# A change to a kernel

A Trainium2 kernel in raw Bass. Each change is traced through the code before it is run; then its result is given, and at the end why.

## The inputs

From the reference program:

~~~python
D_MODEL = 1024
BATCH = 1
SEQ = 512
DEPTH = 2
DEC_BATCH = 1
DEC_SEQ = 64
PAST_LEN = 256
CHUNK = 64
Q_BLOCK = 128
N_EVEN = (DEPTH + 1) // 2
N_ODD = DEPTH // 2
DEEP_ALPHA = (2.0 * DEPTH) ** 0.25
DEEP_BETA = (8.0 * DEPTH) ** -0.25
EPS = 1e-6
D_FF = 2816
GDN_H = 4
GDN_DK = 128
GDN_DV = 128
GDN_CONV = 4
GDN_QKV = GDN_H * (2 * GDN_DK + GDN_DV)
MLA_H = 4
MLA_NOPE = 128
MLA_ROPE = 64
MLA_V = 128
MLA_Q_LORA = 256
MLA_KV_LORA = 128
MLA_SCALE = (MLA_NOPE + MLA_ROPE) ** -0.5
ROPE_THETA = 10000.0
OFF_Z = GDN_QKV
OFF_B = OFF_Z + GDN_H * GDN_DV
OFF_A = OFF_B + GDN_H
OFF_QA = OFF_A + GDN_H
OFF_KVA = OFF_QA + MLA_Q_LORA
IN_COLS = OFF_KVA + MLA_KV_LORA + MLA_ROPE
MIX_OUT = GDN_H * GDN_DV + MLA_H * MLA_V
S5_M = 16
S5_G = D_MODEL // S5_M
S5_P = 64
kernel_name = 'hybrid_streaming_gdn_mla_s5'
~~~

The reference program's inputs, by name, type and shape:

~~~text
x_prompt: float32 [1, 512, 1024]
x_sample: float32 [1, 64, 1024]
c_prompt: float32 [1, 1024]
c_sample: float32 [1, 1024]
cache_mla_latent: float32 [1, 1, 256, 128]
cache_mla_krope: float32 [1, 1, 256, 64]
state_gdn: float32 [1, 1, 4, 128, 128]
state_gdn_conv: float32 [1, 1, 3, 1536]
state_s5_re: float32 [1, 1, 64, 64]
state_s5_im: float32 [1, 1, 64, 64]
w_ada: float32 [2, 1024, 9216]
b_ada: float32 [2, 9216]
ln_g: float32 [2, 3, 1024]
ln_b: float32 [2, 3, 1024]
w_ff_in: float32 [2, 2, 1024, 5632]
w_ff_out: float32 [2, 2, 2816, 1024]
w_mix_in: float32 [1, 1024, 2504]
gdn_conv_w: float32 [1, 4, 1536]
gdn_a_log: float32 [1, 4]
gdn_dt_bias: float32 [1, 4]
gdn_norm_w: float32 [1, 128]
mla_q_norm: float32 [1, 256]
mla_w_q_b: float32 [1, 256, 768]
mla_kv_norm: float32 [1, 128]
mla_w_kv_b: float32 [1, 128, 1024]
w_mix_out: float32 [1, 1024, 1024]
s5_lambda_re: float32 [1, 64, 64]
s5_lambda_im: float32 [1, 64, 64]
s5_log_dt: float32 [1, 64]
s5_b_re: float32 [1, 64, 64, 16]
s5_b_im: float32 [1, 64, 64, 16]
s5_c_re: float32 [1, 64, 16, 64]
s5_c_im: float32 [1, 64, 16, 64]
s5_d: float32 [1, 1024]
s5_w_glu: float32 [1, 1024, 1024]
s5_w_out: float32 [1, 1024, 1024]
~~~

## The kernel

This version passes the check below. Parts that the changes do not touch are left out, as marked.

~~~python
from contextlib import ExitStack
import numpy as np
import concourse.bass as bass
from concourse import mybir
F32 = mybir.dt.float32
F32R = mybir.dt.float32r
ALU = mybir.AluOpType
ACT = mybir.ActivationFunctionType
AX = mybir.AxisListType
P = 128
D = 1024
KD = D // P
# ... lines 13 to 64 left out
N_CONST = 7 + 1
# ... lines 66 to 71 left out
        self.eng, self.sem, self.n = eng, sem, 0
# ... lines 73 to 76 left out
def trunk(nc, i, o):
    stack = ExitStack()
    sem = lambda name: stack.enter_context(nc.semaphore(name))
# ... lines 80 to 86 left out
        def __init__(self, at, end):
            self.at, self.end = at, end
        def __call__(self, name, shape, dt=F32):
            words = 1
            for s in shape[1:]:
                words *= s
            t = nc.alloc_sbuf_tensor_at(name, shape, dt, offset=self.at)
            self.at += -(-words * 4 // 32) * 32
            assert self.at <= self.end, (name, self.at, self.end)
            return t
    x = Region(X0, U0)("x", [P, KD, TOKENS])
    ru = Region(U0, A0)
    u_hi, u_lo = (ru(n, [P, KD, TOKENS], F32R) for n in ("u_hi", "u_lo"))
    ra = Region(A0, W0)
    h_hi, h_lo = (ra(n, [P, HS, TOKENS], F32R) for n in ("h_hi", "h_lo"))
    rw = Region(W0, E0)
    w_raw = rw("w_raw", [P, NS, BLOCK])
    w_lo = nc.alloc_sbuf_tensor_at("w_lo", [P, NS, BLOCK], F32R, offset=W0)
    w_hi = rw("w_hi", [P, NS, BLOCK], F32R)
    re = Region(E0, TOP)
    ident = re("ident", [P, P])
    mean_w = re("mean_w", [P, P])
    masks = re("masks", [P, 7, P])
    swap = re("swap", [P, 3, P])
    onecol = re("onecol", [P, 32])
    mod = re("mod", [P, 3 * NMOD, KD, 2])
    c_col = re("c_col", [P, KD, 2])
    b_ada = re("b_ada_sb", [P, 3 * NMOD, KD])
    u_scale, u_shift, res_gate = (re(n, [P, NMOD, KD, 2]) for n in ("u_scale", "u_shift", "res_gate"))
    ln_g, ln_b = (re(n, [P, NMOD, KD]) for n in ("ln_g_sb", "ln_b_sb"))
    cols = re("cols", [P, NCOLS])
    sqrt_table = re("sqrt_table", [P, 1])
    E1 = re.at
    rt = Region(E1, TOP)
    sg, hf = (rt(n, [P, 2, TOKENS]) for n in ("sg", "hf"))
    c_act = rt("c_act", [P, 2, D])
    ada_w = rt("ada_w", [P, 2, 2, D])
    ada_out = rt("ada_out", [P, 2, D])
    uf = nc.alloc_sbuf_tensor_at("uf", [P, KD, TOKENS], F32, offset=A0)
    u_f32 = nc.alloc_sbuf_tensor_at("u_f32", [P, KD, TOKENS], F32, offset=U0 + KD * TOKENS * 4)
    def ln_scratch(n, at):
        hi = A0 + at * TOKENS * 4
        lo = hi + HS * TOKENS * 4
        return (nc.alloc_sbuf_tensor_at(f"sq{n}", [P, SQ, HALF], F32, offset=hi),
                nc.alloc_sbuf_tensor_at(f"ln_std{n}", [P, 2, HALF], F32, offset=lo),
                nc.alloc_sbuf_tensor_at(f"ln_rstd{n}", [P, 2, HALF], F32, offset=lo + TOKENS * 4))
    ln_tail = ln_scratch("_tail", SEGS[1][1])
    ln_front = (nc.alloc_sbuf_tensor_at("sq_front", [P, SQ, HALF], F32, offset=A0),
                nc.alloc_sbuf_tensor_at("ln_std_front", [P, 2, HALF], F32, offset=A0 + 2 * TOKENS * 4),
                nc.alloc_sbuf_tensor_at("ln_rstd_front", [P, 2, HALF], F32, offset=A0 + 3 * TOKENS * 4))
    def ln_tiles(n):
        return ln_front if n == 4 else ln_tail
    sum_tail = nc.alloc_sbuf_tensor_at("sum_tail", [P, TOKENS], F32, offset=A0 + SEGS[1][1] * TOKENS * 4)
    sum_front = nc.alloc_sbuf_tensor_at("sum_front", [P, TOKENS], F32, offset=A0)
    def tile_sum(n):
        return sum_front if n == 4 else sum_tail
    ada_w0 = nc.alloc_sbuf_tensor_at("ada_w0", [P, KD, KD, P], F32, offset=U0)
    ada_w1 = nc.alloc_sbuf_tensor_at("ada_w1", [P, KD, D], F32, offset=A0)
    ps = nc.alloc_psum_tensor("ps", [P, 8, 512], F32)
    def pair(n, width=HALF):
        return ps[:, 2 * n:2 * n + 2, 0:width]
    s_in = sem("conditioning_loaded")
    s_in2 = sem("conditioning_loaded_again")
    s_cst = sem("constants_loaded")
# ... lines 151 to 156 stand in the diff
    s_mod0 = sem("first_modulation_row_summed")
    s_mod1 = sem("second_modulation_row_summed")
    s_raw = [sem(f"weight_block_loaded_{n}") for n in range(NS)]
    s_whi = sem("weight_hi_ready")
    s_wlo = sem("weight_lo_ready")
    s_blk = sem("block_product_done")
    s_bh = sem("first_half_product_done")
    s_ra = sem("first_half_residual_ready")
    s_evac = sem("block_banks_free")
    s_sg = sem("silu_ready")
    s_hh = sem("hidden_hi_ready")
    s_hl = sem("hidden_ready")
    s_ts = sem("ln_tile_sum_ready")
    s_mean = sem("ln_mean_ready")
    s_cen = sem("ln_centred")
    s_sq = sem("ln_square_ready")
    s_var = sem("ln_square_summed")
    s_std = sem("ln_std_ready")
    s_ri = sem("ln_reciprocal_ready")
    s_rs = sem("ln_reciprocal_spread")
    s_nrm = sem("ln_normed")
    s_uf = sem("u_prompt_modulated")
    s_us = sem("u_sample_modulated")
    s_sv = sem("u_scales_ready")
    s_uhi = sem("u_hi_ready")
    s_up = sem("u_ready")
    s_x = sem("x_ready")
    s_dve = sem("vector_step")
    s_act = sem("scalar_step")
    s_out = sem("outputs_stored")
    first = {}
    n = 0
    for name, count in STREAM:
        first[name] = n
        n += count
    n_blocks = n
    done = lambda name: first[name] + dict(STREAM)[name]
    WIDTH = []
# ... lines 195 to 203 stand in the diff
    def split_hi(act, g):
        if g >= n_blocks:
            return
        act.wait_ge(s_raw[g % NS], 16 * (g // NS + 1))
        act.activation(w_hi[:, g % NS, 0:WIDTH[g]], w_raw[:, g % NS, 0:WIDTH[g]], ACT.Copy).then_inc(s_whi, 1)
    def split_lo(dve, g):
        if g >= n_blocks:
            return
        dve.wait_ge(s_raw[g % NS], 16 * (g // NS + 1))
        dve.wait_ge(s_whi, g + 1)
        dve.tensor_tensor(w_lo[:, g % NS, 0:WIDTH[g]], w_raw[:, g % NS, 0:WIDTH[g]],
                          w_hi[:, g % NS, 0:WIDTH[g]].bitcast(F32), ALU.subtract).then_inc(s_wlo, 1)
    def three(pe, out, wh, wl, mh, ml, start, stop):
        m = None
        for n_, (w, mv) in enumerate(((wh, mh), (wh, ml), (wl, mh))):
            for a in range(2):
                m = pe.matmul(out[:, a, :], w, mv[:, a, :], start=start and n_ == 0, stop=stop and n_ == 2)
        return m
    def three_half(pe, out, wh, wl, mh, ml, start, stop):
        m = None
        for n_, (w, mv) in enumerate(((wh, mh), (wh, ml), (wl, mh))):
            m = pe.matmul(out, w, mv, start=start and n_ == 0, stop=stop and n_ == 2)
        return m
    def weights(g, tiles, kk):
        return [w[:, g % NS, 0:kk * tiles * P].rearrange("p (k m c) -> p k m c", k=kk, m=tiles) for w in (w_hi, w_lo)]
    def keep_warm(pe, bank_, count):
        w = w_hi[:, first["mla"] % NS, :]
        for _ in range(count):
            pe.matmul(ps[:, bank_, :], w[:, 0:P], w[:, P:P + 512], start=True, stop=True)
    def tile_of(t):
        return t if callable(t) else (lambda k: t[:, k, :])
    def product(pe, name, b, tiles, kk, mov_hi, mov_lo, ready=None):
        g, hi, lo = first[name] + b, tile_of(mov_hi), tile_of(mov_lo)
        wh, wl = weights(g, tiles, kk)
        pe.wait_ge(s_wlo, g + 1)
        if g >= 2:
            pe.wait_ge(s_evac, g - 1)
        for m_ in range(tiles):
            for k in range(kk):
                if ready is not None and m_ == 0:
                    ready(k)
                mm = three(pe, pair(2 * (b % 2) + m_), wh[:, k, m_, :], wl[:, k, m_, :],
                           halves(hi(k)), halves(lo(k)), k == 0, k == kk - 1)
        mm.then_inc(s_blk, 1)
    def half_step(pe, g, b, tiles, kk, hi, lo, a, k):
        wh, wl = weights(g, tiles, kk)
        for m_ in range(tiles):
            mm = three_half(pe, pair(2 * (b % 2) + m_)[:, a, :], wh[:, k, m_, :], wl[:, k, m_, :],
                            halves(hi(k))[:, a, :], halves(lo(k))[:, a, :], k == 0, k == kk - 1)
        return mm
    def head(pe, name, n):
        g, hi, lo = first[name], tile_of(u_hi), tile_of(u_lo)
        pe.wait_ge(s_wlo, g + 1)
        if n:
            pe.wait_ge(s_ra, 2 * n)
        for k in range(KD):
            wait_u_half(pe, n, 0, k)
            half_step(pe, g, 0, 2, KD, hi, lo, 0, k)
            if n and k == 1:
                late_mean(pe, n - 1, 1)
        if n:
            square_sums(pe, n - 1, 1)
        pe.wait_ge(s_wlo, g + 2)
        for k in range(KD):
            if n and k == 3:
                rstd_spread(pe, n - 1, 1)
            half_step(pe, g + 1, 1, 2, KD, hi, lo, 0, k)
        for b in range(2):
            for k in range(KD):
                if b == 0:
                    wait_u_half(pe, n, 1, k)
                mm = half_step(pe, g + b, b, 2, KD, hi, lo, 1, k)
            mm.then_inc(s_blk, 1)
    def tail(pe, name, n, kk, mov_hi, mov_lo):
        g, hi, lo = first[name] + KD - 2, tile_of(mov_hi), tile_of(mov_lo)
        for b in range(2):
            pe.wait_ge(s_wlo, g + b + 1)
            pe.wait_ge(s_evac, g + b - 1)
            if b:
                mean_of_sum(pe, n, 1)
            for k in range(kk):
                mm = half_step(pe, g + b, b, 1, kk, hi, lo, 0, k)
            mm.then_inc(s_bh, 1)
        mean_of_sum(pe, n, 0)
        squares = {5: (0,), 6: (1,), 7: (2,), 8: (3, 4), 9: (5,), 10: (6, 7)}
        for b in range(2):
            for k in range(kk):
                step = b * kk + k
                if step == 2:
                    late_mean(pe, n, 0)
                for t in squares.get(step, ()):
                    square_sum(pe, n, 0, t)
                if step == 14:
                    rstd_spread(pe, n, 0)
                mm = half_step(pe, g + b, b, 1, kk, hi, lo, 1, k)
            mm.then_inc(s_blk, 1)
    def out_tensor(pe, name, n, kk, mov_hi, mov_lo, ready=None):
        for b in range(KD - 2):
            product(pe, name, b, 1, kk, mov_hi, mov_lo, ready if b == 0 else None)
        tail(pe, name, n, kk, mov_hi, mov_lo)
# ... lines 304 to 310 stand in the diff
        for s, (j0, n) in enumerate(SEGS):
            name = f"in{f}{s}"
            if s == 0:
                head(pe, name, n_ln)
            for b in range(0 if s else 2, n):
                product(pe, name, b, 2, KD, u_hi, u_lo)
            h0 = FT * f + j0
            hidden = lambda k: pe.wait_ge(s_hl, h0 + (n - 2 if k == 0 else n)) if k in (0, n - 2) else None
            if s == 0:
                for b in range(KD):
                    product(pe, f"out{f}{s}", b, 1, n, h_hi, h_lo, hidden if b == 0 else None)
            else:
                out_tensor(pe, f"out{f}{s}", n_ln, n, h_hi, h_lo, hidden)
    def ffn_scalar(act, f):
        for s, (j0, n) in enumerate(SEGS):
            g0 = first[f"in{f}{s}"]
            for b in range(n):
                split_hi(act, g0 + b + 2)
                act.wait_ge(s_blk, g0 + b + 1)
                act.activation(halves(sg[:, b % 2, :]), pair(2 * (b % 2)), ACT.Silu).then_inc(s_sg, 1)
            g1 = first[f"out{f}{s}"]
            stages = s5_parameter_stages_scalar(act)[f"out{f}{s}"] if f == 2 else {}
            for b in range(KD if s == 0 else KD - 2):
                split_hi(act, g1 + b + 2)
                if b in stages:
                    stages[b]()
        ln_scalar(act, f"out{f}1", (0, 2, 3, 5)[f])
    def ffn_vector(dve, f):
        site = (0, 2, 3, 5)[f]
        stages = s5_parameter_stages_vector(dve) if f == 2 else {}
        for s, (j0, n) in enumerate(SEGS):
            g0, h0 = first[f"in{f}{s}"], FT * f + j0
            for b in range(n):
                split_lo(dve, g0 + b + 2)
                dve.wait_ge(s_sg, h0 + b + 1)
                dve.tensor_tensor(halves(hf[:, b % 2, :]), pair(2 * (b % 2) + 1), halves(sg[:, b % 2, :]),
                                  ALU.mult).then_inc(s_evac, 1)
                dve.wait_ge(s_evac, g0 + b + 1)
                dve.tensor_copy(h_hi[:, b, :], hf[:, b % 2, :]).then_inc(s_hh, 1)
                dve.wait_ge(s_hh, h0 + b + 1)
                dve.tensor_tensor(h_lo[:, b, :], hf[:, b % 2, :], h_hi[:, b, :].bitcast(F32),
                                  ALU.subtract).then_inc(s_hl, 1)
                dve.wait_ge(s_hl, h0 + b + 1)
                if (f, s) in ADA_IN:
                    ada_unit(dve, ADA_IN[f, s], b // 2, b % 2)
                if (f, s) == (2, 1):
                    stages["in21"][b]()
            if s == 0:
                gate_vector(dve, site)
                for b in range(KD):
                    split_lo(dve, first[f"out{f}0"] + b + 2)
                    residual(dve, f"out{f}0", site, b)
                    if f == 0:
                        ada_unit(dve, SEGS[0][1], b // 2, b % 2)
                    if f == 2 and b in stages["out20"]:
                        stages["out20"][b]()
        out_vector(dve, f"out{f}1", site, stages.get("out21", {}))
    def residual_part(dve, site, b, lo, hi, st):
        a = lo // HALF
        return dve.scalar_tensor_tensor(out=x[:, b, lo:hi], in0=pair(2 * (b % 2))[:, a, lo - a * HALF:hi - a * HALF],
                                        scalar=res_gate[:, site, b, st:st + 1], in1=x[:, b, lo:hi], op0=ALU.mult,
                                        op1=ALU.add)
    def residual(dve, name, site, b):
        dve.wait_ge(s_blk, first[name] + b + 1)
# ... lines 375 to 472 left out
        if a:
            eng.wait_ge(s_us, KD * n + k + 1)
    nth = lambda n: n - (n > 4)
    def u_gpsimd(pool, n):
        for a in range(2):
            for k in range(KD):
                pool.wait_ge(s_uhi, ln_count(nth(n), a, k))
                pool.tensor_tensor(half(u_lo, k, a), half(u_f32, k, a), half(u_hi, k, a).bitcast(F32),
                                   ALU.subtract).then_inc(s_up, 1)
    def sum_gpsimd(pool, n):
        for b in range(1, KD - 2):
            pool.wait_ge(s_evac, first[LN_NAMES[n]] + b + 1)
            if b >= 2:
                pool.wait_ge(s_ts, SUM_STEPS * n + b - 1)
            pool.tensor_tensor(tile_sum(n)[:, :], x[:, 0, :] if b == 1 else tile_sum(n)[:, :], x[:, b, :],
                               ALU.add).then_inc(s_ts, 1)
        pool.wait_ge(s_ra, 2 * n + 1)
        pool.wait_ge(s_ts, SUM_STEPS * n + SUM_STEPS - 1)
        pool.tensor_tensor(tile_sum(n)[:, 0:HALF], tile_sum(n)[:, 0:HALF], half(x, KD - 2, 0),
                           ALU.add).then_inc(s_ts, 1)
    def wait_u_half(eng, n, a, k):
        eng.wait_ge(s_up, ln_count(nth(n), a, k))
    def wait_u(eng, n):
        wait_u_half(eng, n, 1, KD - 1)
    def ln_vector(dve, name, n):
        g_next = done(name)
        ln_std, ln_rstd = ln_tiles(n)[1:]
        if n < NMOD - 1:
            scale_vector(dve, n + 1)
        dve.wait_ge(s_bh, 2 * n + 1)
        residual_part(dve, n, KD - 2, 0, HALF, 0).then_inc(s_ra, 1)
        dve.wait_ge(s_bh, 2 * n + 2)
        residual_part(dve, n, KD - 1, 0, HALF, 0).then_inc(s_ra, 1)
        for a in range(2):
            dve.wait_ge(s_mean, 2 * n + a + 1)
            for k in range(KD):
                dve.tensor_tensor(half(x, k, a), half(x, k, a), pair(1)[:, a, :], ALU.subtract).then_inc(s_cen, 1)
            split_lo(dve, g_next + a)
            dve.wait_ge(s_std, 2 * n + a + 1)
            dve.reciprocal(ln_rstd[:, a, 0:QW], ln_std[:, a, 0:QW]).then_inc(s_ri, 1)
            dve.wait_ge(s_sq, ln_count(n, a, KD - 1))
            dve.wait_ge(s_cen, ln_count(n, a, KD - 1))
            dve.wait_ge(s_rs, 2 * n + a + 1)
            for k in range(KD):
                if a == 0 and k == KD - 2:
                    for b in range(KD - 2, KD):
                        dve.wait_ge(s_blk, first[name] + b + 1)
                        residual_second_half(dve, n, b)
                dve.tensor_tensor(half(x, k, a), half(x, k, a), spread_rstd(a), ALU.mult).then_inc(s_nrm, 1)
                if a and n < NMOD - 1 and k:
                    u_sample(dve, n + 1, k - 1)
        if n == NMOD - 1:
            return
        u_sample(dve, n + 1, KD - 1)
        wait_modulated(dve, n + 1)
        dve.wait_ge(s_nrm, ln_count(n, 1, KD - 1))
        for k in range(KD):
            dve.tensor_scalar(x[:, k, :], x[:, k, :], ln_g[:, n, k:k + 1], ln_b[:, n, k:k + 1],
                              ALU.mult, ALU.add).then_inc(s_x, 1)
        dve.wait_ge(s_x, KD * (n + 1))
    def ada_product(dve, w, t, st, n):
        flat = mod[:, :, :, :].rearrange("p c k b -> p (c k) b")
        ts = slice(t, t + 1) if isinstance(t, int) else bass.ds(t, 1)
        return dve.scalar_tensor_tensor(out=ada_out[:, n % 2, :], in0=w, scalar=1.0, in1=c_act[:, st, :],
# ... lines 537 to 552 stand in the diff
            for r in range(2):
                if not fresh:
                    pool.wait_ge(s_ada_t, 8 * v + 4 * r - 4)
                t = KD + 4 * v + 2 * r
                ts = slice(t, t + 2) if isinstance(v, int) else bass.ds(t, 2)
                pool.dma_start(ada_w[:, r, :, :], i["w_ada"][:, ts, :]).then_inc(s_ada_w[r], 16)
        if part == 0:
            body(u0 // 2, u0 == 0)
            return
        with pool.Fori(u0 // 2 + 1, u1 // 2) as v:
            body(v)
    def ada_unit(dve, u0, i_, r):
        dve.wait_ge(s_ada_w[r], 16 * (u0 // 2 + 1) + 16 * i_)
        for n in range(4):
            done_ = 4 * (u0 + r) + n - 1 + 8 * i_
            if not isinstance(i_, int) or done_ > 0:
                dve.wait_ge(s_ada_t, done_)
# ... lines 570 to 576 stand in the diff
            for k in range(KD):
                mm = pe.matmul(ps[:, 0, 2 * m_:2 * m_ + 2], ada_w0[:, m_, k, :], c_col[:, k, :],
                               start=k == 0, stop=k == KD - 1)
        mm.then_inc(s_mod0, 1)
    def with_bias(dve, c, src):
        bias = b_ada[:, c, :].rearrange("p (k b) -> p k b", b=1).broadcast_to([P, KD, 2])
        return dve.tensor_tensor(mod[:, c, :, :], src, bias, ALU.add)
    def ada_vector_first(dve):
        dve.wait_ge(s_ada_c, 1)
        for t in range(KD):
            if t % 2 == 0:
                dve.wait_ge(s_w1[t // 2], 16)
            for st in range(2):
                n = 2 * t + st
                if n >= 2:
                    dve.wait_ge(s_mod1, n - 1)
                ada_product(dve, ada_w1[:, t, :], KD + t, st, n).then_inc(s_mod1, 1)
        dve.wait_ge(s_mod1, 2 * KD)
        dve.wait_ge(s_cst, 16 * N_CONST)
        dve.wait_ge(s_mod0, 1)
        with_bias(dve, 0, ps[:, 0, 0:2 * KD].rearrange("p (k b) -> p k b", b=2))
    def gate_vector(dve, n):
        dve.wait_ge(s_ada_t, 2 * KD * (3 * n + 1))
        chains["dve"].step(with_bias(dve, 3 * n + 2, mod[:, 3 * n + 2, :, :]))
        w = 1.0 if n % 3 == 1 else 0.5
        chains["dve"].step(dve.tensor_scalar(res_gate[:, n, :, :], mod[:, 3 * n + 2, :, :], 1.0, w / ALPHA,
                                             ALU.add, ALU.mult))
    def scale_vector(dve, n):
        link = chains["dve"].step
        shift, scale = mod[:, 3 * n, :, :], mod[:, 3 * n + 1, :, :]
        if n:
            dve.wait_ge(s_ada_t, 2 * KD * 3 * n)
            with_bias(dve, 3 * n, shift)
        link(with_bias(dve, 3 * n + 1, scale))
        if n == 0:
            dve.tensor_scalar(u_scale[:, 0, :, :], scale, 1.0, None, ALU.add)
            link(dve.tensor_copy(u_shift[:, 0, :, :], shift))
            dve.nop().then_inc(s_sv, 1)
            return
        g = ln_g[:, n - 1, :].rearrange("p (k b) -> p k b", b=1).broadcast_to([P, KD, 2])
        b = ln_b[:, n - 1, :].rearrange("p (k b) -> p k b", b=1).broadcast_to([P, KD, 2])
        link(dve.tensor_scalar(scale, scale, 1.0, None, ALU.add))
        dve.tensor_tensor(u_scale[:, n, :, :], scale, g, ALU.mult)
        link(dve.tensor_tensor(u_shift[:, n, :, :], scale, b, ALU.mult))
        dve.tensor_tensor(u_shift[:, n, :, :], u_shift[:, n, :, :], shift, ALU.add).then_inc(s_sv, 1)
    ra = Region(A0, W0)
    xp = ra("xp", [P, QT, PADW])
    zg = ra("zg", [P, HEADS, TOKENS])
    qa = ra("qa", [P, 2, TOKENS])
    KV0 = ra.at
    kvraw = ra("kvraw", [P, TOKENS])
    misc = ra("misc", [P, TOKENS])
    ckv = ra("ckv", [P, KPAD])
    RM0 = ra.at
    rows_b = Region(RM0, W0)
    rm, rn = (rows_b(n, [P, TOKENS]) for n in ("rm", "rn"))
    rd = Region(A0, A0 + 20480)
    kd = rd("kd", [P, 5 * HEADS, P])
    uv = rd("uv", [P, 5 * HEADS, P])
    rr = Region(A0 + 20480, A0 + QT * PADW * 4)
    rows, t1, gcum = (rr(n, [P, TOKENS]) for n in ("rows", "t1", "gcum"))
    rt2 = Region(E1, TOP)
    qkv = rt2("qkv", [P, QT, TOKENS])
    ctmp = rt2("ctmp", [P, 2, PADW])
# ... lines 641 to 700 left out
    s_ct = sem("frame_columns_turned")
    s_col = sem("frame_columns_ready")
# ... lines 703 to 726 left out
    def mix_sync(sp):
        stream_load(sp, "mix_in", lambda b: i["w_mix_in"][b, :, :])
        stream_load(sp, "mla", lambda b: (i["w_q_b"], i["w_kv_b"])[b])
        stream_load(sp, "mix_out", lambda b: i["w_mix_out"][b, :, :])
# ... lines 731 to 782 left out
    def mix_in_scalar(act):
        def evacuate(src, t):
            act.activation(xp[:, t:t + 1, 3:3 + HALF], src[:, 0:1, :], ACT.Copy)
            act.activation(xp[:, t:t + 1, 3 + HALF:3 + SEQ], src[:, 1:2, 0:SEQ - HALF], ACT.Copy)
            return act.activation(xp[:, t:t + 1, SEQ + 6:PADW], src[:, 1:2, SEQ - HALF:HALF], ACT.Copy)
        def conv_silu(t):
            act.wait_ge(s_conv, 4 * t + 4)
            act.activation(qkv[:, t, 0:SEQ], ctmp[:, t % 2, 0:SEQ], ACT.Silu)
            act.activation(qkv[:, t, SEQ:TOKENS], ctmp[:, t % 2, SEQ + 3:SEQ + 3 + DEC],
                           ACT.Silu).then_inc(s_qkv, 1)
# ... lines 793 to 983 left out
    def norms_vector(dve):
        dve.wait_ge(s_ct, 1)
        dve.tensor_copy(ctok[:, 0:4, :], ps[:, 0, :].rearrange("p (b c) -> p b c", b=4))
        dve.tensor_copy(ctok[0:64, 4, :], ps[0:64, 1, 0:P]).then_inc(s_col, 1)
        dve.wait_ge(s_ru, 10)
        dve.wait_ge(s_col, 1)
# ... lines 990 to 996 left out
    def bank(n_, rows_=P, width=P):
# ... lines 998 to 1007 left out
    def gdn_tensor(pe):
# ... lines 1009 to 1077 left out
        pe.wait_ge(s_col, 1)
# ... lines 1079 to 1100 left out
    def gdn_scalar(act):
# ... lines 1102 to 1116 left out
        act.wait_ge(s_col, 1)
# ... lines 1118 to 1300 left out
    def scan_scalar(act):
        act.activation(zg[:, :, :], zg[:, :, :], ACT.Silu).then_inc(s_zs, 1)
# ... lines 1303 to 1393 left out
    def mla_tensor(pe):
# ... lines 1395 to 1425 left out
        for n_, (w, src) in enumerate(((swap[:, 0, :], qr[:, 0, :]), (swap[:, 0, :], qr[:, 1, :]),
                                       (swap[0:64, 1, :], misc[0:64, :]), (swap[0:64, 2, :], misc[0:64, :]))):
            for a in range(2):
                mm = pe.matmul(pair(n_)[:, a, :], w, halves(src)[:, a, :], start=True, stop=True)
# ... lines 1430 to 1467 left out
    def mla_scalar(act):
# ... lines 1469 to 1485 left out
        for n in range(NU + 3):
# ... lines 1487 to 1493 left out
            if 2 <= n < NU + 2:
                u = n - 2
                h, q0, nq, k0, nk = UNITS[u]
                act.wait_ge(s_tp, u + 1)
                if u >= 2:
                    act.wait_ge(s_pv, u - 1)
                full = nk // P
                src = ps[:, 2 + u % 2, :].rearrange("p (t c) -> p t c", c=P)
                ins = act.activation(ppt[:, u % 2, 0:full, 0:nq], src[:, 0:full, 0:nq], ACT.Copy)
                if nk % P:
                    ins = act.activation(ppt[0:nk % P, u % 2, full, 0:nq], src[0:nk % P, full, 0:nq], ACT.Copy)
                ins.then_inc(s_pc, 1)
            if n >= 3 and n % 4 == 2:
                h, q0, nq, k0, nk = UNITS[n - 3]
                gi = (n - 3) // 4
                act.wait_ge(s_pv, n - 2)
                act.activation(u_hi[:, 4:8, q0:q0 + nq],
                               ps[:, 4 + gi % 2, 0:HEADS * nq].rearrange("p (h t) -> p h t", h=HEADS),
                               ACT.Copy).then_inc(s_oh, 1)
    def mla_vector(dve):
        link = chains["dve"].step
        split_lo(dve, g_mla + 2)
        split_lo(dve, g_mla + 3)
        dve.wait_ge(s_rope, 32)
        for j in range(2):
            dve.wait_ge(s_rp, j + 1)
            link(dve.tensor_tensor(halves(rtmp[:, :]), pair(j), halves(rope[:, 1, :]), ALU.mult))
            link(dve.tensor_tensor(qr[:, j, :], qr[:, j, :], rope[:, 0, :], ALU.mult))
            dve.tensor_tensor(qr[:, j, :], qr[:, j, :], rtmp[:, :], ALU.add).then_inc(s_kr, 1)
            dve.wait_ge(s_kr, j + 1)
        dve.wait_ge(s_rp, 4)
        link(dve.tensor_tensor(halves(kr[:, 0:TOKENS]), pair(2), halves(rope[:, 0, :]), ALU.mult))
        link(dve.tensor_tensor(halves(rtmp[:, :]), pair(3), halves(rope[:, 1, :]), ALU.mult))
        dve.tensor_tensor(kr[:, 0:TOKENS], kr[:, 0:TOKENS], rtmp[:, :], ALU.add).then_inc(s_kr, 1)
        for n in range(NU + 3):
            if n < NU:
                h, q0, nq, k0, nk = UNITS[n]
                dve.wait_ge(s_sc, n + 1)
                if q0 < SEQ:
                    link(dve.memset(score(n, CH, nk - CH, nk), -1e30))
                link(dve.tensor_reduce(sm[0:nq, 0, n:n + 1], score(n, nq, 0, nk), AX.X, ALU.max))
                dve.tensor_scalar(sm[0:nq, 1, n:n + 1], sm[0:nq, 0, n:n + 1], -MLA_SCALE, None,
                                  ALU.mult).then_inc(s_mx, 1)
            if 1 <= n <= NU:
                u = n - 1
                h, q0, nq, k0, nk = UNITS[u]
                dve.wait_ge(s_sx, u + 1)
                link(dve.reciprocal(sm[0:nq, 3, u:u + 1], sm[0:nq, 2, u:u + 1]))
                dve.tensor_scalar(pp[0:nq, u % 3, 0:nk], pp[0:nq, u % 3, 0:nk], sm[0:nq, 3, u:u + 1], None,
                                  ALU.mult).then_inc(s_pn, 1)
            if n >= 3 and n % 4 == 2:
                h, q0, nq, k0, nk = UNITS[n - 3]
                gi = (n - 3) // 4
                dve.wait_ge(s_oh, 4 + gi + 1)
                dve.tensor_tensor(u_lo[:, 4:8, q0:q0 + nq],
                                  ps[:, 4 + gi % 2, 0:HEADS * nq].rearrange("p (h t) -> p h t", h=HEADS),
                                  u_hi[:, 4:8, q0:q0 + nq].bitcast(F32), ALU.subtract).then_inc(s_ol, 1)
    def mix_tensor(pe):
        mix_in_tensor(pe)
        gdn_tensor(pe)
        scan_tensor(pe)
        mla_tensor(pe)
        pe.wait_ge(s_ol, 9)
        out_tensor(pe, "mix_out", 1, KD, u_hi, u_lo)
    def out_scalar(act, name, n):
# ... lines 1559 to 1565 stand in the diff
        mix_in_scalar(act)
        gdn_scalar(act)
        scan_scalar(act)
        onorm_scalar(act)
        mla_scalar(act)
        out_scalar(act, "mix_out", 1)
    def mix_vector(dve):
        dve.wait_ge(s_ada_t, 4 * UNITS0)
        mix_in_vector(dve)
        gdn_vector(dve)
        scan_vector(dve)
        onorm_vector(dve)
        mla_vector(dve)
        gate_vector(dve, 1)
        out_vector(dve, "mix_out", 1)
        dve.wait_ge(s_out, 96)
    rp = Region(U0, A0)
    rot = rp("rot", [P, 2, PAIRS, NC])
    rho = rp("rho", [P, PAIRS, NC])
    bp = rp("bp", [P, 2, PAIRS, 32])
    S_SLOT = (first["glu"] + 2) % NS
    u3 = nc.alloc_sbuf_tensor_at("u3", [P, 2, 8, P], F32, offset=W0 + S_SLOT * BLOCK * 4)
    y3 = nc.alloc_sbuf_tensor_at("y3", [P, 2, SUB, P], F32, offset=W0 + (NS + S_SLOT) * BLOCK * 4)
    SQ0 = A0 + SEGS[1][1] * TOKENS * 4
    u2 = Region(A0 + KD * TOKENS * 4, SQ0)("u2", [P, 2, 8, NC])
    rq = Region(A0 + HS * TOKENS * 4, SQ0 + HS * TOKENS * 4)
    eb = rq("eb", [P, 2, 2, 4, P])
    tz = [rq(f"tz{n}", [P, 8, P]) for n in range(2)]
    ta, tb = (rq(n, [P, 4, NC]) for n in ("ta", "tb"))
    rl = Region(SQ0 + HS * TOKENS * 4, W0)
    bz, zz = (rl(n, [P, 2, 4, NC]) for n in ("bz", "zz"))
    rs = Region(E1, E1 + 4 * TOKENS * 4)
    be = rs("be", [P, 2, 2, 4, P])
    rz = Region(E1 + 4 * TOKENS * 4, TOP)
    par = rz("par", [P, 5, PAIRS])
    sc = rz("sc", [P, 9, PAIRS])
    ah = rz("ah", [P, 2, PAIRS])
    steps = rz("steps", [P, 17 + NC])
    d_skip = rz("d_skip", [P, KD])
    d_diag = rz("d_diag", [P, KD, 16])
    bb = rz("bb", [P, 2, PAIRS, 16])
    MAT = 2 * 4 * (SUB + 1) * 16 * 4
    WM1 = rz.at
    pw = rz("pw", [P, 2, PAIRS, SUB + 1])
    c_par = rz("c_par", [P, 2, PAIRS, 16])
    pa, pb = (rz(n, [P, 4 * 9 * 16]) for n in ("pa", "pb"))
    WM0 = rz.at
    wm_new = rz("wm_new", [P, 2, 4, SUB + 1, 16])
    WM2 = rz.at
    rz.at += MAT
    be_new = nc.alloc_sbuf_tensor_at("be_new", [P, 2, 4, P], F32, offset=WM2)
    wm = [nc.alloc_sbuf_tensor_at(f"wm{n}", [P, 2, 4, SUB + 1, 16], F32, offset=at) for n, at in enumerate((WM0, WM1, WM2))]
    xx = rz("xx", [P, 2, 2, 4, NC + 1])
    fin = rz("fin", [P, 2, 2, PAIRS])
    LAG0 = (SUB - 1) * 16
    hst = rz("hst", [P, LAG0 + P])
    b_par = nc.alloc_sbuf_tensor_at("b_par", [P, 2, PAIRS, 16], F32, offset=WM0)
    ang = nc.alloc_sbuf_tensor_at("ang", [P, PAIRS * (SUB + 1)], F32, offset=WM2)
    rnd = nc.alloc_sbuf_tensor_at("rnd", [P, PAIRS * (SUB + 1)], F32, offset=WM2 + 1152)
    lag_rows = nc.dram_tensor("lag_rows", [KD, P, LAG0 + P], F32, kind="Internal").ap()
    end_matrices = nc.dram_tensor("end_matrices", [KD, P, 2, 4, P], F32, kind="Internal").ap()
    output_matrices = nc.dram_tensor("output_matrices", [KD, P, 2, 4, SUB + 1, 16], F32, kind="Internal").ap()
    s_par = sem("s5_parameters_loaded")
# ... lines 1629 to 1661 left out
    def s5_sync(sp):
        glu = lambda b: i["w_glu"][b, :, :]
        g0 = first["glu"]
        for b in range(4):
            if b == 2:
                for n in range(KD):
                    frame_matrix_load(sp, n)
                sp.wait_ge(s_y5, KD)
            g = g0 + b
            sp.wait_ge(s_blk, g - NS + 1)
            sp.dma_start(w_raw[:, g % NS, 0:WIDTH[g]], glu(b)).then_inc(s_raw[g % NS], 16)
        stream_load(sp, "s5_out", lambda b: i["w_s5_out"][b, :, :])
# ... lines 1674 to 1677 left out
    def frame_matrix_load(sp, n):
        sp.wait_ge(s_hc, n + 1)
        sp.dma_start(lag_rows[n, :, :], hst[:, :]).then_inc(s_hs, 16)
        sp.wait_ge(s_hs, 16 * (n + 1))
        if n >= 2:
            sp.wait_ge(s_yo, n - 1)
        for j in range(SUB):
            sp.dma_start(tz[n % 2][16 * j:16 * j + 16, :, :],
# ... lines 1686 to 1701 left out
    def s5_gpsimd(pool):
        pool.wait_ge(s_ada_t, 4 * ADA_UNITS)
        for dst, src in ((par[:, :, :], i["s5_par"]), (steps[:, :], i["steps"]), (b_par[:, :, :, :], i["s5_b"]),
                         (c_par[:, :, :, :], i["s5_c"]), (d_skip[:, :], i["s5_d"])):
            pool.dma_start(dst, src).then_inc(s_par, 16)
# ... lines 1707 to 2048 left out
            if n >= 1:
                pe.wait_ge(s_y3, n)
            for g in range(8):
                m = pe.matmul(ps[0:NC, 4 + g % 2, (g // 2) * P:(g // 2) * P + P], u2[:, r, g, :], tz[r][:, g, :],
                              start=g < 2, stop=False)
            m.then_inc(s_yo, 1)
        def state_output(u):
            r = u % 2
            pe.wait_ge(s_x5, u + 1)
            for q in range(4):
                for z in range(2):
                    for h in range(2):
                        rows_ = slice(64 * h, 64 * h + 64)
                        m = pe.matmul(ps[0:NC, 4 + h, q * P:q * P + P], xx[rows_, r, z, q, 0:NC],
                                      wm[u % 3][rows_, z, q, 1:SUB + 1, :].rearrange("p j c -> p (j c)"),
                                      start=False, stop=q == 3 and z == 1)
            m.then_inc(s_t4, 1)
        def output_turn(u):
            pe.wait_ge(s_y3, u + 1)
            if u >= 1:
                pe.wait_ge(s_yg, u)
            for s in range(SUB):
                m = pe.transpose(ps[:, 6 + s // 4, (s % 4) * NC:(s % 4) * NC + NC], y3[0:NC, u % 2, s, :],
                                 ident[0:NC, 0:NC])
            m.then_inc(s_y5, 1)
        pe.wait_ge(s_evac, first["glu"])
        end_matrix_turn(0)
        frames_turn(0)
        pe.wait_ge(s_bp, 4)
        regroup(0)
        lags(0)
        frames_turn(1)
        for n in range(KD):
            end_inputs(n)
            if n >= 1:
                state_output(n - 1)
            if n + 1 < KD:
                regroup(n + 1)
                lags(n + 1)
                end_matrix_turn(n + 1)
            if n >= 1:
                output_turn(n - 1)
            frame_output(n)
            if n + 2 < KD:
                frames_turn(n + 2)
        state_output(KD - 1)
        output_turn(KD - 1)
        product(pe, "glu", 0, 2, KD, u_hi, u_lo, lambda k: pe.wait_ge(s_yl, k + 1))
        for b in range(1, 4):
            product(pe, "glu", b, 2, KD, u_hi, u_lo)
        out_tensor(pe, "s5_out", 4, KD, glu_hi, lambda k: h_lo[:, k, :], lambda k: pe.wait_ge(s_gl, k + 1))
    constant_loads = [(ident[:, :], i["ident"]), (mean_w[:, :], i["mean_w"]), (onecol[:, :], i["onecol"]),
                      (b_ada[:, :, :], i["b_ada"]), (ln_g[:, :, :], i["ln_g"]), (ln_b[:, :, :], i["ln_b"]),
                      (cols[:, :], i["cols"])]
    chains = {}
    block = stack.enter_context(nc.Block())
    @block.sync
    def _(sp):
        ada_sync(sp)
        ffn_sync(sp, 0)
        mix_sync(sp)
        ffn_sync(sp, 1)
        ffn_sync(sp, 2)
        s5_sync(sp)
# ... lines 2113 to 2119 stand in the diff
        u_gpsimd(pool, 0)
        ada_load(pool, 0, UNITS0, 1)
        sum_gpsimd(pool, 0)
        u_gpsimd(pool, 1)
        mix_gpsimd(pool)
        pool.wait_ge(s_ol, 9)
        pool.dma_start(c_act[:, :, :], i["c"]).then_inc(s_in2, 16)
        ada_load(pool, UNITS0, ADA_IN[2, 0], 0)
        sum_gpsimd(pool, 1)
        u_gpsimd(pool, 2)
        ada_load(pool, UNITS0, ADA_IN[2, 0], 1)
        ada_load(pool, ADA_IN[2, 0], ADA_UNITS, 0)
        sum_gpsimd(pool, 2)
        u_gpsimd(pool, 3)
        ada_load(pool, ADA_IN[2, 0], ADA_UNITS, 1)
        s5_gpsimd(pool)
        sum_gpsimd(pool, 4)
        u_gpsimd(pool, 5)
        sum_gpsimd(pool, 5)
        for a in range(2):
            for k in range(KD):
                pool.wait_ge(s_x, KD * (NMOD - 1) + KD * a + k + 1)
                pool.dma_start(half(o["y"], k, a), half(x, k, a)).then_inc(s_out, 16)
        pool.wait_ge(s_out, 16 * (2 * KD + STORES))
# ... lines 2144 to 2153 stand in the diff
            u_scalar(act, 0, a)
        ffn_scalar(act, 0)
        mix_scalar(act)
        ffn_scalar(act, 1)
        ffn_scalar(act, 2)
        s5_scalar(act)
        ffn_scalar(act, 3)
    @block.vector
    def _(dve):
        chains["dve"] = Chain(dve, s_dve)
        chains["s5"] = Chain(dve, s_s5v)
        ada_vector_first(dve)
        scale_vector(dve, 0)
        for b in range(2):
            split_lo(dve, b)
        for k in range(KD):
            u_sample(dve, 0, k)
        ffn_vector(dve, 0)
        mix_vector(dve)
        dve.wait_ge(s_ada_c, 2)
        ffn_vector(dve, 1)
        ffn_vector(dve, 2)
        s5_vector(dve)
        ffn_vector(dve, 3)
    @block.tensor
    def _(pe):
        ada_tensor_first(pe)
        ffn_tensor(pe, 0)
        mix_tensor(pe)
        ffn_tensor(pe, 1)
        ffn_tensor(pe, 2)
        late_mean(pe, 3, 1)
        square_sums(pe, 3, 1)
        rstd_spread(pe, 3, 1)
        s5_tensor(pe)
        ffn_tensor(pe, 3)
        late_mean(pe, 5, 1)
        square_sums(pe, 5, 1)
        rstd_spread(pe, 5, 1)
    stack.close()
def mixer_layout(a, n, tiles):
    w = n["w_mix_in"][0]
    z = lambda c: np.zeros((D, c), np.float32)
    w = np.concatenate([w[:, 0:1536], w[:, 2312:2440], w[:, 2440:2504], w[:, 2048:2052], z(28), w[:, 2052:2056], z(28),
                        w[:, 2056:2312], w[:, 1536:2048]], axis=1)
    a["w_mix_in"] = tiles(w, 2, KD)
    qb = n["mla_w_q_b"][0].reshape(256, HEADS, 192)
    qb = np.concatenate([qb[:, :, 0:128].reshape(256, 512), qb[:, :, 128:].reshape(256, 256)], axis=1)
    a["w_q_b"] = tiles(qb, 6, 2)[0]
    kb = n["mla_w_kv_b"][0].reshape(128, HEADS, 256)
    a["w_kv_b"] = np.ascontiguousarray(np.concatenate([kb[:, :, 0:128].reshape(128, 512),
                                                       kb[:, :, 128:].reshape(128, 512)], axis=1))
    a["w_mix_out"] = tiles(n["w_mix_out"][0], 1, KD)
    a["conv_state"] = np.ascontiguousarray(n["state_gdn_conv"][0, 0].reshape(3, QT, P).transpose(2, 1, 0))
    a["gdn_state"] = np.ascontiguousarray(n["state_gdn"][0, 0].transpose(1, 0, 2))
    a["cache_latent"] = np.ascontiguousarray(n["cache_mla_latent"][0, 0].T)
    kt = n["cache_mla_krope"][0, 0].T
    a["cache_rope"] = np.concatenate([kt, kt])
    for k, src, per in (("w_glu", "s5_w_glu", 2), ("w_s5_out", "s5_w_out", 1)):
        a[k] = tiles(n[src][0], per, KD)
    two = lambda v: v.reshape(PAIRS, P, *v.shape[2:]).swapaxes(0, 1)
    a["s5_par"] = np.stack([two(v) for v in (n["s5_lambda_re"][0], n["s5_lambda_im"][0],
                                             np.repeat(n["s5_log_dt"][0][:, None], 64, axis=1),
                                             n["state_s5_re"][0, 0], n["state_s5_im"][0, 0])], axis=1)
# ... lines 2218 to 2271 left out
def kernel(**inputs):
# ... lines 2273 to 2285 left out
    a["c_col"] = feat(np.stack([n["c_prompt"][0], n["c_sample"][0]], axis=1))
# ... lines 2287 to 2295 left out
    for s, (j0, m) in enumerate(SEGS):
        a[f"w_out{s}"] = np.ascontiguousarray(w[:, :, :, j0:j0 + m]).reshape(4, KD, P, m * P)
# ... lines 2298 to 2306 left out
~~~

## The check

Each version is built for the chip and then run in the instruction-level simulator with its race detector on. The run must end, and the outputs must be finite and agree with the reference within bounds. A version can fail by a data race, a semaphore race, a deadlock, NaN or inf, wrong values, a read of memory that it has not written, or a refusal by the build. The simulator fills memory that was never written with NaN and refuses most reads of bytes that still belong to an earlier tile. The race detector takes semaphore waits and drains, with what follows from them, as order. Queue order serves between TensorE's matmuls and transposes, except in the row-tile case below; on another engine it does not order a compute instruction's write after an earlier compute instruction's read, whatever the distance. It also counts as data races, when nothing orders them, two engines on one PSUM bank and 32-partition quadrant, reads included; two matmuls from different row tiles of one tiling mode into one bank and quadrant; and two Pool instructions in which different Q7 cores both read or both write the same 16 partitions, the cores being counted from each operand's start partition. A wait on an engine's compute instruction covers its earlier compute instructions. Most reads of SBUF or PSUM bytes last written under another tensor's name are refused, padding included.

## Change 1, to the kernel above

~~~diff
--- before.py
+++ after.py
@@ -151,6 +151,8 @@
     s_w0 = [sem(f"first_modulation_weights_{n}") for n in range(4)]
     s_w1 = [sem(f"second_modulation_weights_{n}") for n in range(4)]
     s_ada_w = [sem(f"modulation_weights_{n}") for n in range(2)]
+    s_ccol = sem("conditioning_column_loaded")
+    s_colr = sem("conditioning_column_ready")
     s_ada_c = sem("conditioning_ready")
     s_late = sem("late_constants_loaded")
     s_ada_t = sem("modulation_tile_summed")
@@ -195,9 +197,11 @@
     for name, count in STREAM:
         w_ = (SEGS[int(name[-1])][1] * P if name[:3] == "out" else KD * P if name in ("mix_out", "s5_out") else BLOCK)
         WIDTH += [1536, 1024] if name == "mla" else [w_] * count
-    def stream_load(sp, name, src):
+    def stream_load(sp, name, src, behind_first=None):
         for b in range(dict(STREAM)[name]):
             g = first[name] + b
+            if b == 1 and behind_first:
+                behind_first()
             if g >= NS:
                 sp.wait_ge(s_blk, g - NS + 1)
             sp.dma_start(w_raw[:, g % NS, 0:WIDTH[g]], src(b)).then_inc(s_raw[g % NS], 16)
@@ -304,7 +308,7 @@
     def ffn_sync(sp, f):
         for s, (j0, n) in enumerate(SEGS):
             win, wout = i["w_in"][f], i[f"w_out{s}"][f]
-            stream_load(sp, f"in{f}{s}", lambda b: win[j0 + b, :, :])
+            stream_load(sp, f"in{f}{s}", lambda b: win[j0 + b, :, :], (lambda: x_load(sp)) if (f, s) == (0, 0) else None)
             stream_load(sp, f"out{f}{s}", lambda b: wout[b, :, :])
     def ffn_tensor(pe, f):
         n_ln = (0, 2, 3, 5)[f]
@@ -537,16 +541,28 @@
                                         op0=ALU.mult, op1=ALU.mult,
                                         accum_out=flat[:, ts, st:st + 1].rearrange("p a b -> p (a b)"))
     def ada_sync(sp):
-        sp.dma_start(c_col[:, :, :], i["c_col"]).then_inc(s_in, 16)
-        sp.dma_start(c_act[:, :, :], i["c"]).then_inc(s_in, 16)
-        for j in range(4):
+        def shift_weights(j):
             sp.dma_start(ada_w0[:, 2 * j:2 * j + 2, :, :],
                          i["w_ada0"][:, 2 * j:2 * j + 2, :, :]).then_inc(s_w0[j], 16)
+        def scale_weights(j):
             sp.dma_start(ada_w1[:, 2 * j:2 * j + 2, :], i["w_ada"][:, 2 * j:2 * j + 2, :]).then_inc(s_w1[j], 16)
-    def conditioning_scalar(act, loaded, again):
-        act.wait_ge(loaded, 16 if again else 32)
-        if not again:
-            act.activation(c_col[:, :, :], c_col[:, :, :], ACT.Silu)
+        sp.dma_start(c_col[:, :, :], i["c_col"]).then_inc(s_ccol, 16)
+        shift_weights(0)
+        sp.dma_start(c_act[:, :, :], i["c"]).then_inc(s_in, 16)
+        scale_weights(0)
+        scale_weights(1)
+        shift_weights(1)
+        scale_weights(2)
+        shift_weights(2)
+        scale_weights(3)
+        shift_weights(3)
+    def x_load(sp):
+        sp.dma_start(x[:, :, :], i["x"]).then_inc(s_cst, 16)
+    def conditioning_column(act):
+        act.wait_ge(s_ccol, 16)
+        act.activation(c_col[:, :, :], c_col[:, :, :], ACT.Silu).then_inc(s_colr, 1)
+    def conditioning_scalar(act, loaded):
+        act.wait_ge(loaded, 16)
         act.activation(c_act[:, :, :], c_act[:, :, :], ACT.Silu).then_inc(s_ada_c, 1)
     def ada_load(pool, u0, u1, part):
         def body(v, fresh=False):
@@ -570,7 +586,7 @@
             ada_product(dve, ada_w[:, r, n // 2, :], 2 * KD + 2 * (u0 + r) + n // 2 + 4 * i_, n % 2,
                         n).then_inc(s_ada_t, 1)
     def ada_tensor_first(pe):
-        pe.wait_ge(s_ada_c, 1)
+        pe.wait_ge(s_colr, 1)
         for m_ in range(KD):
             if m_ % 2 == 0:
                 pe.wait_ge(s_w0[m_ // 2], 16)
@@ -1559,7 +1575,7 @@
         for b in range(KD - 2):
             split_hi(act, first[name] + b + 2)
             if n == 1 and b == 2:
-                conditioning_scalar(act, s_in2, True)
+                conditioning_scalar(act, s_in2)
         ln_scalar(act, name, n)
     def mix_scalar(act):
         act.wait_ge(s_ada_t, 4 * UNITS0)
@@ -2113,7 +2129,7 @@
         ffn_sync(sp, 3)
     @block.gpsimd
     def _(pool):
-        pool.wait_ge(s_mod1, 2 * KD - 2)
+        pool.wait_ge(s_cst, 16 * N_CONST)
         ada_load(pool, 0, UNITS0, 0)
         pool.dma_start(masks[:, :, :], i["masks"]).then_inc(s_late, 16)
         pool.dma_start(swap[:, :, :], i["swap"]).then_inc(s_late, 16)
@@ -2144,10 +2160,10 @@
     @block.scalar
     def _(act):
         chains["act"] = Chain(act, s_act)
-        act.dma_start(x[:, :, :], i["x"]).then_inc(s_cst, 16)
+        conditioning_column(act)
         for dst, src in constant_loads:
             act.dma_start(dst, src).then_inc(s_cst, 16)
-        conditioning_scalar(act, s_in, False)
+        conditioning_scalar(act, s_in)
         for b in range(2):
             split_hi(act, b)
         for a in range(2):
~~~

### Trace

1. The hunks in order.
   - Semaphores: `s_ccol` and `s_colr` are added.
   - `stream_load`: gains `behind_first`, called before block `b == 1`.
   - `ffn_sync`: passes `x_load` for (f, s) = (0, 0) only.
   - `ada_sync`: c_col now increments `s_ccol`, c_act increments `s_in`, and the eight `ada_w0`/`ada_w1` loads are reordered.
   - `x_load`: moves the x DMA to SP, still on `s_cst`.
   - `conditioning_column`: Silu on `c_col`, increments `s_colr`. `conditioning_scalar` loses its third argument.
   - `ada_tensor_first`: waits `s_colr` in place of `s_ada_c`.
   - `out_scalar`: two-argument call.
   - Pool start: waits `s_cst` 16 * N_CONST in place of `s_mod1` 14.
   - Scalar start: the x DMA goes, `conditioning_column` comes before the constant loads, and the two-argument call follows.

2. Do all ten loads of `ada_sync` survive the reorder? `shift_weights` is called with 0, 1, 2, 3 and `scale_weights` with 0, 1, 2, 3. Each j writes slots 2j and 2j+1 of its own tensor and raises its own `s_w0[j]` or `s_w1[j]` to 16. PE waits `s_w0[m_ // 2]` at m_ = 0, 2, 4, 6 and DVE waits `s_w1[t // 2]` at t = 0, 2, 4, 6. Each semaphore has a single DMA behind it, so issue order on the SP queue carries no meaning and each wait of 16 means landed data.

3. Does the split of `s_in` leave a count short? `s_in` formerly reached 32 by two DMAs; now c_act alone brings it to 16, and the caller passes `s_in` with `act.wait_ge(loaded, 16)`. `s_ccol` reaches 16 by c_col alone. For the second use, `pool.dma_start(c_act[:, :, :], i["c"]).then_inc(s_in2, 16)` gives 16, and the wait is 16 as before. Both printed callers use two arguments, matching the new signature. `s_ada_c` still gets 1 from the first call and 2 from the one in `out_scalar`, which is what `ada_vector_first` (1) and the vector block (2) wait for.

4. What did PE get from `s_ada_c` that `s_colr` may not give? The matmul reads `ada_w0[:, m_, k, :]` and `c_col[:, k, :]`, and writes `ps[:, 0, 2m:2m+2]`.
   - `c_col` is loaded (`s_ccol` 16), rewritten in place by the Silu, and that very activation carries `.then_inc(s_colr, 1)`. An engine-attached increment fires on completion, as the Trainium skill's PSUM page says, so PE sees finished data.
   - PE does not read `c_act`, so losing the c_act ordering costs it nothing.
   - Bank 0 has no other printed user this early: DVE reads it only after `dve.wait_ge(s_mod0, 1)`, and the first in00 product sits behind PE's own queue.
   
   That DVE read of bank 0 against PE's next write there deserves a look. The head's matmuls wait on u halves through `wait_u_half`, hence `s_up` from Pool, which waits `s_uhi` from the code that modulates u. The scales for that come from `scale_vector(dve, 0)`, after `with_bias(dve, 0, ps...)`. The lines inside the u code are left out, but the change does not touch them, and PE's `s_ada_c` wait took place before this DVE read and could not have ordered it.

5. The `s_cst` total. `constant_loads` holds ident, mean_w, onecol, b_ada, ln_g, ln_b and cols, seven entries at 16 each = 112, plus x = 16, making 128. `N_CONST = 7 + 1` gives 16 * 8 = 128. Does splitting the increments between the SP and Activation queues make the wait ambiguous? The value 128 needs all eight DMAs in full; no subset meets it. The printed waits, DVE's and the new Pool one, both ask for 128. The increments end there, since `x_load` runs once: `(f, s) == (0, 0)` and `b == 1` occur together once.

6. Could x now be read before it lands? Its readers include the u modulation of site 0 and the vector work. The DMA gave no completion order from the Activation queue before, so the order had to come from a semaphore: `dve.wait_ge(s_cst, 16 * N_CONST)` in `ada_vector_first`, preceding `s_sv`. The body of `u_scalar` is left out. Whether it goes by `s_sv` or `s_cst`, either still implies the x DMA complete. X0..U0 belongs to x alone, so a later landing overwrites nothing.

7. Can the new placements deadlock? SP issues c_col and the ada loads with no wait, then in00 block 0: g = 0, below NS, no wait. At b = 1 `behind_first()` comes before the `g >= NS` test, so x issues with no wait. Last trip of in00: nothing extra. Activation waits `s_ccol` 16, which SP supplies unconditionally, then issues seven loads, then waits `s_in` 16, also unconditional. Pool waits 128, which needs just those. DVE waits `s_ada_c` 1 and `s_w1`, then `s_cst`, then `s_mod0`; PE needs `s_colr` and `s_w0`. No arrow returns to SP.

8. The removed Pool wait, `s_mod1` >= 14, is the most suspicious removal: it held Pool until DVE had nearly finished the first row. Pool's next writes are:
   - `ada_load(pool, 0, UNITS0, 0)`, body(0, True): `ada_w[:, 0]` and `ada_w[:, 1]`. `ada_w` comes from `rt` = Region(E1, TOP), after sg, hf and c_act. It shares no bytes with `ada_w1` (A0) or `ada_w0` (U0). Nothing printed uses qkv, ctmp or other E1 aliases before this point, and DVE's first product writes `ada_out`, a separate allocation.
   - `masks` and `swap`: own slots in `re`, below E1.
   
   Later, Fori v = 1, r = 0 waits `s_ada_t` 8 + 0 - 4 = 4, which the four products of unit 0 supply; r = 1 waits 8. These waits guard slot reuse without `s_mod1`.

9. Pool's first compute writes `u_lo`. With TOKENS = 512 + 64 = 576, `u_hi` takes 8 * 576 * 4 = 18432 bytes, so `u_lo` covers U0 + 18432 to U0 + 36864, while `ada_w0` covers 32768 bytes from U0. The overlap is real. Is the overwrite ordered after PE's reads? Pool waits `s_uhi` first; the u modulation needs site 0's scales, issued after DVE's `s_mod0` wait, and `mm.then_inc(s_mod0, 1)` is the last of PE's reads. An `s_mod1` count never said anything about PE, so the old wait did not cover this either. `sum_gpsimd` writes over `ada_w1` bytes only after an `s_evac` increment, which DVE issues after all its `ada_w1` products.

10. Neighbours and legality. The c_col Silu is an SBUF in-place F32 activation. The c_act Silu behind it touches different bytes. `x_load` is called only when the sync block is built, after its def, and the printed lines rebind neither x nor `i`. `s_ccol` and `s_colr` differ from `s_col`, and so do the name strings. Two more semaphores join a total that cannot be formed here, since lines are left out; the Trainium skill gives 256 per core. No SBUF is added.

11. Weighing: no count is short, no cycle exists, and each moved DMA keeps a full-count wait. The riskiest new access is PE's early read of `c_col`, closed by `.then_inc(s_colr, 1)` on the Silu with `pe.wait_ge(s_colr, 1)`; next is Pool's earlier `ada_w` load, closed by its own bytes in `rt`. What remains is the unseen `u_scalar` wait and the semaphore total. The forecast is a pass.

Verdict before the run: it passes the check (chance of passing: 93 in 100).

### Result

The version passed the check. It also gave the right result on a Trainium2 chip.

## Why change 1 passed

A near version failed with a data race:

~~~text
PsumBankConflict: PSUM bank conflict (core 0): DVE READ(ps) and the earlier PE WRITE(ps) both use PSUM bank 0, partitions 0-31, and nothing orders them: the earlier instruction is PE instruction #4320 and engine DVE is only synchronized with PE instructions through #4316.
Prior Instruction I-11662 :  PE Matmult out=[dt.float32@ps_set+384:[[4096, 128], [1, 128]]] in=[dt.float32@gcum_101_set:[[576, 4], [1, 128]], dt.float32@ident_57_set+3:[[128, 4], [0, 128]]] start_tensor_calc=True stop_tensor_calc=True tile_size=(32, 128) tile_position=(0, 0)  update:S[block_gram_ready_0]++1
[cut]
~~~

From that version to this one:

~~~diff
--- before.py
+++ after.py
@@ -152,6 +152,6 @@
     s_w1 = [sem(f"second_modulation_weights_{n}") for n in range(4)]
     s_ada_w = [sem(f"modulation_weights_{n}") for n in range(2)]
-    s_col = sem("conditioning_column_loaded")
-    s_colc = sem("conditioning_column_ready")
+    s_ccol = sem("conditioning_column_loaded")
+    s_colr = sem("conditioning_column_ready")
     s_ada_c = sem("conditioning_ready")
     s_late = sem("late_constants_loaded")
@@ -547,5 +547,5 @@
         def scale_weights(j):
             sp.dma_start(ada_w1[:, 2 * j:2 * j + 2, :], i["w_ada"][:, 2 * j:2 * j + 2, :]).then_inc(s_w1[j], 16)
-        sp.dma_start(c_col[:, :, :], i["c_col"]).then_inc(s_col, 16)
+        sp.dma_start(c_col[:, :, :], i["c_col"]).then_inc(s_ccol, 16)
         shift_weights(0)
         sp.dma_start(c_act[:, :, :], i["c"]).then_inc(s_in, 16)
@@ -560,6 +560,6 @@
         sp.dma_start(x[:, :, :], i["x"]).then_inc(s_cst, 16)
     def conditioning_column(act):
-        act.wait_ge(s_col, 16)
-        act.activation(c_col[:, :, :], c_col[:, :, :], ACT.Silu).then_inc(s_colc, 1)
+        act.wait_ge(s_ccol, 16)
+        act.activation(c_col[:, :, :], c_col[:, :, :], ACT.Silu).then_inc(s_colr, 1)
     def conditioning_scalar(act, loaded):
         act.wait_ge(loaded, 16)
@@ -587,5 +587,5 @@
                         n).then_inc(s_ada_t, 1)
     def ada_tensor_first(pe):
-        pe.wait_ge(s_colc, 1)
+        pe.wait_ge(s_colr, 1)
         for m_ in range(KD):
             if m_ % 2 == 0:
~~~

All of `trunk` is one Python scope, and the engine bodies are traced only after every semaphore has been bound. A closure therefore uses the last binding of a name. The easiest place to break was the name of the new load semaphore, because `s_col = sem("frame_columns_ready")` is bound further down.

In the near version `s_col = sem("conditioning_column_loaded")` came first, so the c_col DMA's `.then_inc(s_col, 16)` really raised the frame semaphore. That semaphore stood at 16 once the c_col load had landed, long before the frame columns were turned. PE's later `pe.wait_ge(s_col, 1)` then passed before the DVE copies in `norms_vector`, which read `ps[:, 0, :]` after `s_ct` and increment `s_col`.

PE wrote its gram matmul into bank 0 while nothing ordered the DVE read. The message reports this: DVE READ against an earlier PE WRITE, bank 0, partitions 0-31, update `block_gram_ready_0`. It does not print the DVE instruction, so the `norms_vector` copy is the likely one.

This version's `s_ccol` leaves the count of `s_col` to the DVE copy alone. The late binding comes from the code. The bank rule comes from the message and the PSUM page, which has both engines colliding on the chip. The near version's chip run is not run.

The trace in hindsight. Step 10 touched the deciding point when it noted that `s_ccol` and `s_colr` differ from `s_col`, but it never said why: late binding and the waits in `norms_vector` and `gdn_tensor` were not traced, so the main risk was closed only in passing. Step 11 ranked PE's read of `c_col` as riskiest instead.

Step 8 is false in "nearly finished the first row": `s_mod1` is `second_modulation_row_summed`, and the products use `KD + t`; its 14 of 16 belong to the second row.

Step 6 left the `u_scalar` wait and step 10 the semaphore total to unseen lines. That no left-out line rebinds the new names was also unchecked. The pass settles these doubts for the simulated build, and the chip run gave a right result.

To carry over. When a change adds a semaphore to a function whose engine bodies are closures traced at the end, search the whole function for another binding of that Python name, and for each wait on it check that only the intended increments can meet it.
